# A change to a kernel

A Trainium2 kernel in raw Bass. Each change is traced through the code before it is run; then its result is given, and at the end why.

## The inputs

From the reference program:

~~~python
D_MODEL = 1024
BATCH = 1
SEQ = 256
DEPTH = 1
ATTN_HEADS = 6
ATTN_HEAD_DIM = 64
ATTN_WIDTH = ATTN_HEADS * ATTN_HEAD_DIM
MOBA_BLOCK = 256
MOBA_TOPK = 3
MOBA_QUERY_CHUNK = 64
SSD_HEADS = 6
SSD_HEAD_DIM = 64
SSD_WIDTH = SSD_HEADS * SSD_HEAD_DIM
SSD_GROUPS = 2
SSD_STATE = 128
SSD_CONV = 4
SSD_CHUNK = 128
XBC_WIDTH = SSD_WIDTH + 2 * SSD_GROUPS * SSD_STATE
POOL_WINDOWS = (2, 4, 8, 16)
POOL_GROUPS = len(POOL_WINDOWS)
POOL_GROUP_DIM = 64
POOL_WIDTH = POOL_GROUPS * POOL_GROUP_DIM
MIX_WIDTH = ATTN_WIDTH + SSD_WIDTH + POOL_WIDTH
IN_PROJ_WIDTH = 3 * ATTN_WIDTH + SSD_WIDTH + XBC_WIDTH + SSD_HEADS + POOL_WIDTH
FFN_HIDDEN = ((8 * D_MODEL // 3 + 255) // 256) * 256
NORM_EPS = 1e-6
NEG_INF = -1e30
CTX_LEN = 256
GRID_W = 64
N_HEADS = 8
HEAD_DIM = 64
D_ATTN = N_HEADS * 2 * HEAD_DIM
D_HYENA = D_MODEL
SHORT_CONV = 3
FILTER_EMB = 33
FILTER_ORDER = 64
DECAY_TARGET = 1e-2
FAST_DECAY_PCT = 0.3
SLOW_DECAY_PCT = 1.5
D_FF = 2816
ROPE_THETA = 10000.0
def setup_inputs(seed=0):
    out = dict(first_inputs(seed))
    for name, value in second_inputs(seed + 1).items():
        if name != "x":
            out[name + "_2"] = value
    return out
def setup_inputs(seed=0):
    import zlib
    import numpy as np
    out = dict(_drawn_inputs(seed))
    spreads = {}
    factors = {'conv_b': 3.688,
     'b_ada_2': 3.528,
     'norm_g_2': 4.758,
     'hy_conv_b_2': 8.0,
     'filt_b1_2': 6.502,
     'filt_b2_2': 5.885,
     'filt_b3_2': 4.794,
     'filt_freq_2': 8.0,
     'lambda_k1_2': 8.0,
     'subln_g_2': 8.0}
    for name, (base, spread) in spreads.items():
        noise = np.random.default_rng([zlib.crc32(name.encode()), seed]).standard_normal(out[name].shape)
        drawn = base * np.exp(spread * noise) if base else spread * noise
        out[name] = jnp.asarray(drawn.astype(out[name].dtype))
    for name, factor in factors.items():
        out[name] = (out[name] * factor).astype(out[name].dtype)
    return out
~~~

## The kernel

This version passes the check below. Parts that the changes do not touch are left out, as marked.

~~~python
from contextlib import ExitStack
import numpy as np
import concourse.bass as bass
from concourse import mybir
F32 = mybir.dt.float32
F32R = mybir.dt.float32r
ALU = mybir.AluOpType
ACT = mybir.ActivationFunctionType
AX = mybir.AxisListType
P = 128
D = 1024
KD = D // P
T = 256
# ... lines 14 to 22 left out
HEADS2 = 8
# ... lines 24 to 153 left out
    st = {"in1": stage_slabs("in1", N_IN1 - 1, banks=(0, 1))}
# ... lines 155 to 169 left out
        st[name] = stage_slabs(name, banks=(0, 1))
    for name in ("hy_out", "da_out"):
        st[name] = stage_slabs(name)
# ... lines 173 to 211 left out
def build(nc, d, out):
    st, work, ring = plan()
    with ExitStack() as ctx:
        def keep(name, shape, dt=F32):
            return ctx.enter_context(nc.sbuf_tensor(name, shape, dt))
        def place(at, name, shape, dt=F32):
            with ExitStack() as held:
                if at:
                    held.enter_context(nc.sbuf_tensor(f"below_{name}", [P, at // 4], F32))
                return held.enter_context(nc.sbuf_tensor(name, shape, dt))
        names = {}
        def sem(name):
            if name not in names:
                names[name] = ctx.enter_context(nc.semaphore(name))
            return names[name]
        KB = 1024
# ... lines 228 to 248 left out
        nl = keep("nl", [P, KD, 2 * T], F32R)
        proj = place(0, "proj", [P, KD, 2 * T])
        ygx = place(0, "ygx", [P, 2, D])
        nh = keep("nh", [P, KD, 2 * T], F32R)
        x_, c_ = slice(0, T), slice(T, 2 * T)
# ... lines 254 to 279 left out
        cvec = place(92 * KB, "cvec", [P, KD, T])
# ... lines 281 to 297 left out
        rows_post2 = [place(at * KB, f"rows_post2_{n}", [P, 2, 512]) for n, at in enumerate((88, 100))]
# ... lines 299 to 306 left out
        rot = place(34 * KB, "rot", [P, 2, 2, T])
        p2 = place(34 * KB, "p2", [P, 2, 2, 2 * T])
        otok = place(42 * KB, "otok", [P, 2 * HEADS2, P])
# ... lines 310 to 315 stand in the diff
        yt = place(100 * KB, "yt", [P, 4, T])
        tT = place(50 * KB, "tT", [P, KD, T])
        tda = place(58 * KB, "tda", [P, 4, T])
# ... lines 319 to 324 left out
        def halves(x, n, half):
            r = 4 * n + 2 * half
            return x[:, r:r + 2, c_]
# ... lines 328 to 333 stand in the diff
            if tt < 2:
                return ygx[:, tt, 512 * half:512 * half + 512]
            return ygc[:, tt - 2, :] if half else (ygc0, ygc1)[tt - 2][:, :]
        def part_of(n):
            return (kim if n >= 4 else kre)[:, n % 2, n % 4 // 2 * 512:n % 4 // 2 * 512 + 512]
        ps = ctx.enter_context(nc.psum_tensor("ps", [P, 8, 512], F32))
        def cc(name, n=1):
            return con[:, CC[name]:CC[name] + n]
# ... lines 342 to 344 left out
        ones, ident, tri = cc("ones", P), cc("ident", P), cc("tri", P)
        STAT = 4
        raw_landed = [sem(f"raw_landed{r}") for r in range(RAW)]
        hi_done, lo_done, slab_used = sem("hi_done"), sem("lo_done"), sem("slab_used")
# ... lines 349 to 368 left out
        def _(sp):
            def load_x(half):
                w = slice(4 * half, 4 * half + 4)
                sp.dma_start(xin[:, w, :], d["x"][:, w, :]).then_inc(sem(f"x_landed{half}"), 16)
            load_x(0)
            for g, (kind, x) in enumerate(ring):
# ... lines 375 to 388 left out
            for b, (tt, at, n) in enumerate(OUT_PARTS[:-1]):
                w = slice(at, at + n)
# ... lines 391 to 394 left out
        def _(pool):
# ... lines 396 to 411 left out
            pool.wait_ge(slab_used, 2)
            pool.dma_start(cvec[:, :, :], d["cvec"]).then_inc(sem("c_landed"), 16)
            pool.wait_ge(sem("nh"), since("nh", "mix1") + KD)
            pool.wait_ge(sem("nl"), since("nl", "mix1") + KD)
            pool.wait_ge(sem("sq"), since("sq", "mix1") + KD)
            pool.wait_ge(slab_used, 4)
            pool.dma_start(xr[:, :, :], d["x_rows"]).then_inc(sem("rows_landed"), 16)
            pool.wait_ge(slab_used, 6)
# ... lines 420 to 432 left out
            for g, s in enumerate((pools[0:64, 0, :], pools[64:128, 2, :], pools[0:64, 4, :],
# ... lines 434 to 436 left out
                pool.tensor_tensor(pools[h0:h0 + 64, tl, :], s, u1[h0:h0 + 64, POOL1 + tl, :],
                                   ALU.subtract).then_inc(sem("pool_in_ready"), 1)
# ... lines 439 to 447 left out
            pool.wait_ge(sem("nl"), since("nl", "ffn1") + TURNS["nl"]["ffn1"])
# ... lines 449 to 484 left out
            pool.wait_ge(slab_used, st["up2"][-1].s + 1)
# ... lines 486 to 497 left out
            pool.wait_ge(slab_used, st["down2"][-1].s + 1)
            pool.dma_start(rope[:, :, :], d["rope"]).then_inc(sem("rope_landed"), 16)
            pool.wait_ge(sem("gain_rows_landed"), 96)
            pool.wait_ge(slab_used, st["k2"][0].s + 1)
# ... lines 502 to 516 left out
            for g in range(4):
# ... lines 518 to 525 left out
                if ft:
                    pool.wait_ge(sem("re_summed"), g + 1)
                    pool.wait_ge(sem("yf_ready"), g + 1)
                    for m, y in enumerate((proj, spec_im)):
# ... lines 530 to 532 left out
                        pool.tensor_tensor(high, low, high, ALU.subtract).then_inc(sem("folded"), 1)
            pool.wait_ge(sem("o2_ready"), 2 * HEADS2)
# ... lines 535 to 544 left out
        def _(act):
            act.dma_start(first[:, :], d["params"][:, 0:FIRST]).then_inc(sem("par_landed"), 16)
            def split(s):
# ... lines 548 to 552 left out
                if s >= HL:
                    act.wait_ge(slab_used, s - HL + 1)
                act.activation(hi[:, h, 0:n], raw[:, r, 0:n], ACT.Copy).then_inc(hi_done, 1)
# ... lines 556 to 559 left out
            def up(x):
                q, base = x.j // 2, PAIRS[x.name]
                if x.name != "up2" and x.j % 2 == 0:
                    split(x.s + HL)
                    act.wait_ge(bank_free[x.bank], x.use + 1)
                    act.activation(sg[:, q % 2, 0:T], sg[:, q % 2, 0:T], ACT.Silu,
                                   bias=0.0 if x.name == "up1" else small[:, SHIFT3 + q % 2:SHIFT3 + q % 2 + 1])\
                       .then_inc(sem("gate_open"), 1)
                elif x.j % 2 == 0:
                    if not q:
                        split(x.s + HL)
                    act.wait_ge(slab_used, x.s + 1)
# ... lines 572 to 577 left out
                else:
                    split(x.s + HL)
                    act.wait_ge(bank_free[x.bank], x.use + 1)
                    act.activation(hidden(x, q, 0), gate_tile(x, q), ACT.Copy).then_inc(sem("hh_done"), 1)
# ... lines 582 to 585 left out
            def rounded(m, src, k, cols):
                act.wait_ge(sem("xg"), since("xg", m) + k + 1)
                act.activation(nh[:, k, cols], src[:, k, :], ACT.Identity, bias=shift_of(m, k)).then_inc(sem("nh"), 1)
# ... lines 589 to 593 left out
            def row_root(m, n, parts, squared, col, part, to):
                act.wait_ge(sem("acc"), since("acc", m) + parts)
                act.wait_ge(sem("sq"), since("sq", m) + squared)
                act.activation(small[:, to:to + 1], small[:, col:col + 1], ACT.Sqrt,
                               scale=1.0 / D, bias=small[:, part:part + 1]).then_inc(sem("root"), 1)
            def bank_done(x, b, done):
                if b < 3:
                    act.wait_ge(sem("rows_done"), done + b + 1)
                else:
                    act.wait_ge(slab_used, x.s + 1)
            def pieces_rounded(m, between):
                if m == "pre3":
                    act.wait_ge(slab_used, st["o2"][-1].s + 1)
                    act.activation(nh[:, :, T:T + 2], mod[:, 6 * KD:7 * KD, 0:1].broadcast_to([P, KD, 2]), ACT.Copy)\
                       .then_inc(sem("nh"), 1)
                for n, (bank, k0, kn, tt) in enumerate(PIECES):
                    act.wait_ge(sem("piece_made"), since("piece_made", m) + n + 1)
                    act.activation(nh[:, k0:k0 + kn, tt * P:tt * P + P],
                                   ps[:, bank, 0:kn * P].rearrange("p (k n) -> p k n", k=kn), ACT.Copy)\
                       .then_inc(sem("nh"), 1)
# ... lines 614 to 622 left out
            def root(m, to=None, src=None, bias="eps"):
                act.wait_ge(sem("stat"), since("stat", m) + TURNS["stat"][m])
                act.activation(rtmp[:, :] if to is None else to, ps[:, STAT, 0:T] if src is None else src,
                               ACT.Sqrt, scale=1.0 / D, bias=cc(bias)).then_inc(sem("root"), 1)
            act.wait_ge(sem("dve_step"), 1)
            act.activation(idle[:, 6:7], small[:, 0:1], ACT.Copy)
            act.wait_ge(sem("par_landed"), 16)
            for k in range(KD):
                if k % 4 == 0:
                    act.wait_ge(sem(f"x_landed{k // 4}"), 16)
                act.activation(nh[:, k, x_], xin[:, k, :], ACT.Copy, scale=pc("norm_mix", k))\
                   .then_inc(sem("nh"), 1)
                if k == 3:
# ... lines 636 to 638 left out
                    act.activation(hi[:, 0, 0:512], raw[:, 0, 0:512], ACT.Copy).then_inc(sem("hi_half"), 1)
                    act.activation(hi[:, 0, 512:D], raw[:, 0, 512:D], ACT.Copy).then_inc(hi_done, 1)
# ... lines 641 to 647 left out
            def exps(t):
                for qt, (a, b) in enumerate(((0, 128), (128, 384))):
                    act.wait_ge(sem("nmax_ready"), 2 * t + qt + 1)
                    for h in range(2):
                        o = 4 * t + 2 * qt + h
                        act.activation(prob[:, t % 2, h, a:b], prob[:, t % 2, h, a:b], ACT.Exp,
                                       bias=small[:, 2 + o:3 + o], accum_out=small[:, 14 + o:15 + o])\
                           .then_inc(sem("prob_ready"), 1)
            def v_tokens(t):
                act.wait_ge(sem("vt_ready"), t + 1)
                act.activation(vtok[:, :, t * P:t * P + P],
                               ps[:, VALUES_IN[t], 0:256].rearrange("p (a n) -> p a n", a=2), ACT.Copy)\
                   .then_inc(sem("vtok_copied"), 1)
            def turned(t):
                act.wait_ge(sem("pt_ready"), t + 1)
                act.activation(pT[:, t % 2, :, :], ps[:, 6:8, 0:384], ACT.Copy).then_inc(sem("pt_copied"), 1)
            def mixed_heads(t):
                act.wait_ge(sem("o1_ready"), t + 1)
                act.activation(nh[:, t, c_], ps[:, STAT, 0:T], ACT.Copy).then_inc(sem("o1_hi"), 1)
            for x in st["in1"]:
# ... lines 668 to 674 left out
                elif p > 3:
# ... lines 676 to 679 left out
                if p == 2:
# ... lines 681 to 687 left out
                    act.activation(dtA[0:6, 3, :], dtA[0:6, 3, :], ACT.Ln, bias=cc("one")[0:6, :])\
                       .then_inc(sem("dt_step"), 1)
                if 1 <= p <= 7:
                    j = p - 1
                    act.wait_ge(sem("u1_done"), p + 1)
                    act.activation(cT[:, j, :], u1[:, XBC1 + j, :], ACT.Identity,
                                   scale=pc("conv_w", 21 + j), bias=pc("conv_b", j))\
# ... lines 695 to 706 left out
                if p == 9:
                    act.wait_ge(sem("conv1_done"), 7)
                    for w in (slice(0, NT1), slice(NT1, 7)):
# ... lines 710 to 719 stand in the diff
                    act.activation(btok[:, :, :], ps[:, STAT, 0:256].rearrange("p (g n) -> p g n", g=2),
                                   ACT.Copy).then_inc(sem("btok_copied"), 1)
                    act.wait_ge(sem("seg_ready"), 12)
                    act.activation(seg[:, :, :], seg[:, :, :], ACT.Exp).then_inc(sem("decay1_ready"), 1)
                if p == 13:
                    act.wait_ge(sem("ssd_made"), 4)
                    act.activation(prev[:, :], ps[:, 5, 0:384], ACT.Copy).then_inc(sem("prev_copied"), 1)
                if p == 15:
# ... lines 728 to 730 left out
                    for g in range(2):
                        rows = slice(64 * g, 64 * g + 64)
# ... lines 733 to 736 left out
                if p == 16:
                    prime(3, ACT.Sqrt)
# ... lines 739 to 745 stand in the diff
                if p in (18, 21):
                    mixed_heads((p - 18) // 3)
                if p == 18:
                    for t in range(3):
                        act.wait_ge(sem("ymix_ready"), t + 1)
                        act.activation(nh[:, 3 + t, c_], yssd[:, t, :], ACT.Copy).then_inc(sem("ymix_hi"), 1)
                if p == 19:
                    for t in range(2):
                        act.wait_ge(sem("pool_ready"), 1)
                        act.activation(nh[:, 6 + t, c_], ps[:, 5, t * T:t * T + T], ACT.Copy,
# ... lines 756 to 782 left out
            prime(1, ACT.Silu)
# ... lines 784 to 790 left out
            def sines(n):
                act.wait_ge(sem("sin_arg"), n + 1)
                rows = slice(0, P if n == 2 else 64)
                act.activation(filt3[rows, :], filt[rows, 3, :], ACT.Sin).then_inc(sem("sin_ready"), 1)
            down1 = st["down1"]
            for x in down1[:-2]:
# ... lines 797 to 799 left out
                if x.j == 9:
                    act.wait_ge(sem("rows_turned"), 1)
                    act.activation(gain_cols[0:KD, :], ps[0:KD, 6, 0:P], ACT.Copy).then_inc(sem("rows_copied"), 1)
# ... lines 803 to 806 left out
                if 11 <= x.j < 19:
                    rounded("pre2c", xgc, x.j - 11, c_)
# ... lines 809 to 832 left out
            for k in range(KD):
                act.wait_ge(sem("piece_made"), since("piece_made", "pre2x") + k // 2 + 1)
                act.activation(nh[:, k, x_], ps[:, 4 + k // 2, k % 2 * T:k % 2 * T + T], ACT.Identity,
                               bias=shift_of("pre2x", k)).then_inc(sem("nh"), 1)
            for tt in range(2):
                row_root("pre2x", 2 + tt, 3 + tt, 4 * tt + 3, SQX + 2 * tt + 1, PARTX + 2 + tt, ROOTX + 2 + tt)
            for b in range(4):
                act.wait_ge(sem("rinv"), since("rinv", "pre2x") + 3 + b // 2)
                act.activation(row_piece(b // 2, b % 2), xgf[:, b // 2, b % 2 * 512:b % 2 * 512 + 512], ACT.Copy,
# ... lines 842 to 860 left out
            def operand_pair(m, n, pairs, bank, cols):
                k0, gap = pairs[n]
                act.wait_ge(sem("piece_made"), since("piece_made", m) + n + 1)
                for j in range(2):
                    k = k0 + gap * j
                    act.activation(xv[:, k, :], ps[:, bank, j * T:j * T + T], ACT.Identity, scale=gain_of(m, k),
                                   bias=shift_of(m, k)).then_inc(sem("xg"), 1)
                act.wait_ge(sem("xg"), since("xg", m) + 2 * n + 2)
                act.activation(nh[:, k0:k0 + gap + 1:gap, cols], xv[:, k0:k0 + gap + 1:gap, :], ACT.Copy)\
                   .then_inc(sem("nh"), 1)
            def magnitudes(b):
# ... lines 872 to 878 left out
                elif h:
# ... lines 880 to 887 left out
            for x in down2[:-3]:
# ... lines 889 to 897 left out
                if x.j in (2, 7):
# ... lines 899 to 902 left out
                    act.activation(gain_cols[0:rows, :], ps[0:rows, STAT, 0:P], ACT.Copy)\
# ... lines 904 to 906 left out
            def spectra(n):
                act.wait_ge(sem("kf_ready"), n + 1)
                act.activation(part_of(n), ps[:, SPECTRA_BANKS[n], :], ACT.Copy).then_inc(sem("kf_moved"), 1)
# ... lines 910 to 934 left out
            def conv_middle(x, to, n):
                act.wait_ge(slab_used, x.s + 1)
                j = x.at
                act.activation(to, got(x), ACT.Identity, scale=pc("hy_w", 24 + j), bias=pc("hy_b", j))\
                   .then_inc(sem("conv_mid"), 1)
            for i, x in enumerate(st["mixed"]):
# ... lines 941 to 953 left out
                if 7 <= i <= 10:
                    operand_pair("mod2c", i - 7, PAIRS2C, 6 + i % 2, c_)
            prime(5, ACT.Exp)
            for x in st["k2"]:
# ... lines 958 to 966 stand in the diff
                        act.wait_ge(sem("v_done"), 3 * (x.j // 4) + tt + 1)
                        act.activation(V[:, tt, o:o + 512], ps[:, tt, :], ACT.Copy).then_inc(bank_free[tt], 1)
                    split(x.s + HL)
            def exponentials(r):
# ... lines 971 to 973 left out
                for m in range(2):
                    act.activation(p2[:, r % 2, m, :], ps[:, 4 + m, :], ACT.Exp,
                                   scale=0.125, bias=small[:, 96 + 2 * r + m:97 + 2 * r + m],
                                   accum_out=small[:, 128 + 2 * r + m:129 + 2 * r + m])\
                       .then_inc(sem("prob2_ready"), 1)
            def move_head(r):
                act.wait_ge(sem("pt2_ready"), r + 1)
                act.activation(pT2[r % 2][:, :, :], ps[:, 6, :].rearrange("p (k q) -> p k q", k=4),
                               ACT.Copy).then_inc(sem("pt2_copied"), 1)
            def take_out(r):
                act.wait_ge(sem("o2_ready"), r + 1)
                act.activation(otok[:, r, :], ps[:, 7, 0:P], ACT.Copy,
                               scale=small[:, 160 + 2 * r:161 + 2 * r]).then_inc(sem("otok_ready"), 1)
            def turned_out(j):
                act.wait_ge(sem("ott_ready"), j + 1)
                act.activation(nh[:, j, x_], ps[:, 4 + j % 4, 0:T], ACT.Copy, scale=small[:, 84:85])\
                   .then_inc(sem("o_hi"), 1)
            p = -1
            for name in WOVEN:
                for x in st[name]:
# ... lines 994 to 998 left out
                    if name == "hy_v":
                        if x.j >= 4:
                            act.wait_ge(sem("u_ready"), x.j - 3)
                        elif x.j == 0:
                            act.wait_ge(sem("kernel_folded"), 4)
                        conv_middle(x, cvt[:, x.j % 4, :], None)
                    elif name == "hy_x0":
                        conv_middle(x, x0[:, x.j, :], None)
                    elif name != "hy_out":
                        act.wait_ge(slab_used, x.s + 1)
                        act.wait_ge(sem("yf_ready"), x.j // 2 + 1)
                        act.activation(gT[:, GATE_AT[x.j] + (KD if name == "gate_da" else 0), :], got(x), ACT.Copy)\
# ... lines 1011 to 1013 left out
                    elif p < 32 and p % 2:
                        move_head(p // 2)
                    if p in (8, 9):
                        for g in (2 * p - 16, 2 * p - 15):
                            act.wait_ge(sem("ut_ready"), g + 1)
                            act.activation(ut_half(g // 2, g % 2),
                                           ps[:, 2 + g % 2, :].rearrange("p (a n) -> p a n", a=2), ACT.Copy)\
                               .then_inc(sem("ut_copied"), 1)
                    if p in (32, 33):
                        o = KD * (p - 32)
                        for y in st["gate_hy" if p == 32 else "gate_da"][-2:]:
# ... lines 1025 to 1037 stand in the diff
                    if p == 39:
                        split(x.s + HL)
            def t_rounded(j):
                act.wait_ge(sem("tT_ready"), j + 1)
                act.activation(nh[:, j, c_], tT[:, j, :], ACT.Copy).then_inc(sem("t_hi"), 1)
# ... lines 1043 to 1081 left out
        def _(dve):
# ... lines 1083 to 1090 left out
            def modulation(m, g):
# ... lines 1092 to 1094 left out
                cx, ccx = (cvec[:, 4 * s:4 * s + 4, :].rearrange("p k n -> p (k n)") for s in range(2))
# ... lines 1096 to 1103 left out
            def split(s):
# ... lines 1105 to 1111 left out
                dve.tensor_tensor(lo[:, h, 0:w], raw[:, r, 0:w], hi[:, h, 0:w].bitcast(F32),
                                  ALU.subtract).then_inc(lo_done, 1)
            def got(x):
                return ps[:, x.bank, 0:x.cols]
            def up(x):
# ... lines 1117 to 1121 left out
                if x.name != "up2" and x.j % 2 == 0:
                    dve.wait_ge(slab_used, x.s + 1)
# ... lines 1124 to 1127 left out
                if x.name == "up3" and x.j % 2:
                    dve.wait_ge(slab_used, x.s + 1)
# ... lines 1130 to 1136 left out
                elif x.j % 2:
# ... lines 1138 to 1142 left out
                    dve.wait_ge(slab_used, x.s + 1)
# ... lines 1144 to 1147 left out
                if x.j % 2:
                    dve.wait_ge(sem("hh_done"), base + q + 1)
                    dve.tensor_tensor(hidden(x, q, 1), gate_tile(x, q), hidden(x, q, 0).bitcast(F32),
                                      ALU.subtract).then_inc(sem("hl_done"), 1)
# ... lines 1152 to 1154 left out
            def remainder(m, src, k, cols):
                dve.wait_ge(sem("nh"), since("nh", m) + k + 1)
                dve.scalar_tensor_tensor(nl[:, k, cols], src[:, k, :], shift_of(m, k), nh[:, k, cols].bitcast(F32),
                                         ALU.add, ALU.subtract).then_inc(sem("nl"), 1)
# ... lines 1159 to 1167 left out
            def bank_done(x, b, done):
                if b < 3:
                    dve.wait_ge(sem("rows_done"), done + b + 1)
                else:
                    dve.wait_ge(slab_used, x.s + 1)
# ... lines 1173 to 1187 left out
            def piece_remainders(m):
                first = since("nh", m)
                if m == "pre3":
                    first += 1
                    dve.wait_ge(sem("nh"), first)
                    dve.tensor_tensor(nl[:, :, T:T + 2], mod[:, 6 * KD:7 * KD, 0:1].broadcast_to([P, KD, 2]),
                                      nh[:, :, T:T + 2].bitcast(F32), ALU.subtract).then_inc(sem("nl"), 1)
                for n, (bank, k0, kn, tt) in enumerate(PIECES):
                    tk = slice(tt * P, tt * P + P)
                    dve.wait_ge(sem("nh"), first + n + 1)
                    dve.tensor_tensor(nl[:, k0:k0 + kn, tk],
                                      ps[:, bank, 0:kn * P].rearrange("p (k n) -> p k n", k=kn),
                                      nh[:, k0:k0 + kn, tk].bitcast(F32), ALU.subtract).then_inc(sem("nl"), 1)
# ... lines 1201 to 1212 left out
            for k in range(KD):
                if k % 4 == 0:
                    dve.wait_ge(sem(f"x_landed{k // 4}"), 16)
                dve.wait_ge(sem("nh"), since("nh", "mix1") + k + 1)
                dve.scalar_tensor_tensor(nl[:, k, x_], xin[:, k, :], pc("norm_mix", k),
                                         nh[:, k, x_].bitcast(F32), ALU.mult, ALU.subtract)\
                   .then_inc(sem("nl"), 1)
                if k == 3:
                    for made, done, w in ((sem("hi_half"), sem("lo_half"), slice(0, 512)),
# ... lines 1222 to 1234 left out
            def take_in(x):
                dve.wait_ge(slab_used, x.s + 1)
# ... lines 1237 to 1258 left out
            def normalized(t):
# ... lines 1260 to 1262 left out
                for qt, (a, b) in enumerate(((0, 128), (128, 384))):
                    w = o + 12 + 2 * qt
# ... lines 1265 to 1267 left out
            def head_remainder(t):
                dve.wait_ge(sem("o1_hi"), t + 1)
                dve.tensor_tensor(nl[:, t, c_], ps[:, STAT, 0:T], nh[:, t, c_].bitcast(F32), ALU.subtract)\
# ... lines 1271 to 1276 left out
            def segments(j0, j1):
                for j in range(j0, j1):
                    ch, h = j // 6, j % 6
                    dve.scalar_tensor_tensor(seg[:, j, :], ps[:, (2, 3, 6)[j // 4], (j % 4) * P:(j % 4) * P + P],
                                             small[:, 40 + 6 * ch + h:41 + 6 * ch + h], cc("maskT", P),
                                             ALU.subtract, ALU.add).then_inc(sem("seg_ready"), 1)
            for x in st["in1"]:
# ... lines 1284 to 1286 left out
                if p == 6:
# ... lines 1288 to 1290 left out
                    dve.tensor_tensor(small[:, 64:70], small[:, 52:58], small[:, 40:46], ALU.subtract)\
# ... lines 1292 to 1298 left out
                elif p > 3:
# ... lines 1300 to 1325 left out
                if p == 7:
                    dve.wait_ge(sem("lam_exp"), 1)
                    k = step(dve.tensor_tensor(small[:, 85:86], small[:, 83:84], small[:, 82:83], ALU.subtract))
                    after(k)
                    step(dve.tensor_scalar(small[:, 86:87], small[:, 85:86], LAM_INIT, None, ALU.subtract))
# ... lines 1331 to 1354 left out
                if p == 12:
                    dve.wait_ge(sem("ssd_made"), 3)
                    dve.wait_ge(sem("decay1_ready"), 1)
                    for j in range(4):
                        dve.tensor_tensor(seg[:, 3 * j:3 * j + 3, :], seg[:, 3 * j:3 * j + 3, :],
                                          ps[:, 7, j * P:j * P + P].unsqueeze(1).broadcast_to([P, 3, P]),
# ... lines 1361 to 1367 stand in the diff
                                                 ALU.mult, ALU.add).then_inc(sem("y1_taken"), 1)
                    dve.wait_ge(sem("y1_taken"), 3)
                    dve.tensor_tensor(yssd[:, :, :], yssd[:, :, :], u1[:, Z1:Z1 + 3, :], ALU.mult)\
                       .then_inc(sem("gated_ready"), 1)
# ... lines 1372 to 1378 stand in the diff
                        ins = dve.scalar_tensor_tensor(yssd[a:b, t, :], yssd[a:b, t, :],
                                                       pc("ssd_norm", t)[a:b, :], yrg[a:b, g, :],
                                                       ALU.mult, ALU.mult)
# ... lines 1382 to 1387 left out
                if p == 18:
                    for t in range(3):
# ... lines 1390 to 1392 left out
                        dve.tensor_tensor(nl[:, 3 + t, c_], yssd[:, t, :], nh[:, 3 + t, c_].bitcast(F32),
                                          ALU.subtract).then_inc(sem("ymix_lo"), 1)
                if p == 19:
                    dve.wait_ge(sem("pool_hi"), 2)
                    for t in range(2):
                        dve.scalar_tensor_tensor(nl[:, 6 + t, c_], ps[:, 5, t * T:t * T + T],
                                                 pc("pool_scale", t), nh[:, 6 + t, c_].bitcast(F32),
                                                 ALU.mult, ALU.subtract).then_inc(sem("pool_lo"), 1)
# ... lines 1401 to 1418 left out
            part("ffn1", SQ1 + 2, 3, PART1 + 1)
            split(x.s + HL)
# ... lines 1421 to 1427 stand in the diff
            c1 = float(np.float32(6.28125))
            c2 = float(np.float32(two_pi - c1))
            c3 = float(two_pi - c1 - c2)
            magic = 1.5 * 2.0 ** 23
            def angles(l):
                dve.wait_ge(sem("filt_pre"), l + 1)
                rows = slice(0, P if l == 2 else 64)
# ... lines 1435 to 1438 left out
                after(step(dve.tensor_scalar(t, t, magic, None, ALU.subtract)))
# ... lines 1440 to 1444 left out
            for x in st["down1"][:-2]:
# ... lines 1446 to 1461 left out
                if 12 <= x.j < 20:
                    remainder("pre2c", xgc, x.j - 12, c_)
# ... lines 1464 to 1500 left out
            for k in range(KD):
                dve.wait_ge(sem("nh"), since("nh", "pre2x") + (k | 1) + 1)
                dve.scalar_tensor_tensor(nl[:, k, x_], ps[:, 4 + k // 2, k % 2 * T:k % 2 * T + T],
                                         shift_of("pre2x", k), nh[:, k, x_].bitcast(F32), ALU.add, ALU.subtract)\
                   .then_inc(sem("nl"), 1)
# ... lines 1506 to 1555 left out
            def pair_remainder(m, n, pairs, cols):
                k0, gap = pairs[n]
                dve.wait_ge(sem("nh"), since("nh", m) + n + 1)
                dve.tensor_tensor(nl[:, k0:k0 + gap + 1:gap, cols], xv[:, k0:k0 + gap + 1:gap, :],
                                  nh[:, k0:k0 + gap + 1:gap, cols].bitcast(F32), ALU.subtract).then_inc(sem("nl"), 1)
# ... lines 1561 to 1622 left out
            def rotated(x):
                base = 0 if x.name == "q2" else 8
                dve.wait_ge(slab_used, x.s + 1)
# ... lines 1626 to 1635 left out
                to = kT if x.name == "k2" else qT
                dve.wait_ge(bank_free[x.bank], x.use + 1)
                dve.tensor_tensor(to[:, x.j, x_], same, part, ALU.add).then_inc(sem("rot_done"), 1)
            dve.wait_ge(sem("rope_landed"), 16)
            for i, x in enumerate(st["mixed"]):
# ... lines 1641 to 1649 left out
                if 8 <= i <= 11:
                    pair_remainder("mod2c", i - 8, PAIRS2C, c_)
            for x in st["k2"]:
                split(x.s + HL)
# ... lines 1654 to 1659 stand in the diff
                    for tt in (2, 3):
                        if tt == 2:
                            dve.wait_ge(sem("v_done"), 3 * (x.j // 4) + 3)
                        else:
# ... lines 1664 to 1669 stand in the diff
                if r:
                    dve.wait_ge(sem("pmix_ready"), r)
                o, inv = 128 + 2 * r, 160 + 2 * r
# ... lines 1673 to 1684 left out
            def largest(r):
                dve.wait_ge(sem("s2_ready"), r + 1)
# ... lines 1687 to 1690 left out
            def spectrum(g):
                half, ft = g // 2, g % 2
                pair = "p (a n) -> p a n"
                w = slice(half * 512, half * 512 + 512)
                kr, ki = kre[:, ft, w].rearrange(pair, a=2), kim[:, ft, w].rearrange(pair, a=2)
                ur, ui = (ps[:, 2 + n, :].rearrange(pair, a=2) for n in range(2))
# ... lines 1697 to 1708 left out
            def convolved(j):
                a, b = yt[:, j % 2, :], yt[:, 2 + j % 2, :]
                if j >= 2:
                    dve.wait_ge(sem("yhy_ready"), j - 1)
# ... lines 1713 to 1717 left out
                dve.tensor_tensor(x0[:, j, :], b, x0[:, j, :], ALU.mult).then_inc(sem("yhy_ready"), 1)
            def epilogue(x):
                if x.name == "hy_v":
                    outer_taps(x, cvt[:, x.j % 4, :], KD + x.j + 1)
                elif x.name == "hy_x0":
                    outer_taps(x, x0[:, x.j, :], 2 * KD + x.j + 1)
                elif x.name == "hy_out":
                    dve.wait_ge(slab_used, x.s + 1)
# ... lines 1726 to 1728 left out
            def out_remainder(j):
                dve.wait_ge(sem("o_hi"), j + 1)
                dve.scalar_tensor_tensor(nl[:, j, x_], ps[:, 4 + j % 4, 0:T], small[:, 84:85],
                                         nh[:, j, x_].bitcast(F32), ALU.mult, ALU.subtract)\
# ... lines 1733 to 1735 left out
            for name in WOVEN:
                for x in st[name]:
# ... lines 1738 to 1753 left out
                        mix_maps(p // 2)
                    if p == 39:
# ... lines 1756 to 1761 stand in the diff
                        epilogue(x)
                    if 3 <= p <= 33 and p % 2:
                        square_sum((p - 3) // 2)
                    if p in (28, 30):
                        w = slice(2 * p - 56, 2 * p - 52)
                        dve.wait_ge(sem("yhy_hi"), 1)
# ... lines 1768 to 1774 stand in the diff
                                          ALU.mult).then_inc(sem("otok_scaled"), 1)
                    if 36 <= p < 39:
                        out_remainder(2 * (p - 36))
                        out_remainder(2 * (p - 36) + 1)
            def t_remainder(j):
                dve.wait_ge(sem("t_hi"), j + 1)
                dve.tensor_tensor(nl[:, j, c_], tT[:, j, :], nh[:, j, c_].bitcast(F32),
                                  ALU.subtract).then_inc(sem("t_lo"), 1)
            dve.wait_ge(sem("gates_ready"), 2)
            for x in st["da_out"]:
                dve.wait_ge(slab_used, x.s + 1)
# ... lines 1786 to 1848 left out
            for at in (512, 768):
                w = slice(at, at + 256)
# ... lines 1851 to 1854 left out
        def _(pe):
# ... lines 1856 to 1860 left out
            def products(x, k, x_hi, x_lo, first, last):
                h, wk, o = x.s % HL, slice(k * P, k * P + P), ps[:, x.bank, 0:x.cols]
# ... lines 1863 to 1867 left out
            def dense(x, cols=x_, ready=None, between=None, order=tuple(range(KD))):
                begin(x)
                for n, k in enumerate(order):
                    if between and n == KD - 1:
                        between()
                    if ready in TURNS["nl"]:
                        if n % 2 == 0:
                            pe.wait_ge(sem("nl"), since("nl", ready) + n // 2 + 1)
# ... lines 1876 to 1878 left out
                m.then_inc(slab_used, 1)
# ... lines 1880 to 1884 left out
            def dense_token_major(x):
# ... lines 1886 to 1898 left out
                m.then_inc(slab_used, 1)
# ... lines 1900 to 1914 left out
            def row_slab(x, operand, ready=None, put=bank_products, free=None):
# ... lines 1916 to 1926 left out
                m.then_inc(slab_used, 1)
            def row_tail(slabs, operand, ready=None, put=bank_products, between=None):
                for b in range(4):
                    for x in slabs:
# ... lines 1931 to 1935 left out
                        if b == 3:
                            m.then_inc(slab_used, 1)
# ... lines 1938 to 1971 left out
            def fed(st_up, m):
                for x in st_up:
                    begin(x)
                    for k in range(KD):
                        if x.j == 0 and k % 2 == 0:
                            pe.wait_ge(sem("nl"), since("nl", m) + PIECES_OF_PAIR[k // 2] + (m == "pre3"))
                        o = products(x, k, nh[:, k, 0:x.cols], nl[:, k, 0:x.cols], k == 0, k == KD - 1)
                    o.then_inc(slab_used, 1)
# ... lines 1980 to 2034 left out
            def first_slab(x):
                o = ps[:, x.bank, x_]
                for half in range(2):
# ... lines 2038 to 2042 left out
                    for k in range(4 * half, 4 * half + 4):
                        wk = slice(k * P, k * P + P)
                        pe.wait_ge(sem("nl"), since("nl", "mix1") + k + 1)
# ... lines 2046 to 2053 left out
                m.then_inc(slab_used, 1)
            for x in st["in1"]:
                p = x.j
                if p > 1:
# ... lines 2058 to 2062 left out
                    for k in range(KD):
                        m = products(x, k, nh[:, k, x_], nl[:, k, x_], k == 0, k == KD - 1)
                    m.then_inc(slab_used, 1)
                else:
                    first_slab(x)
                if p == 2:
                    pe.wait_ge(sem("con_landed"), 16)
                    pe.wait_ge(sem("dt_by_vector"), 2)
                    mm(ps[0:N_DT, 0, T:2 * T], cc("fold", N_DT), dt_quarters[:, :], start=True, stop=True)\
# ... lines 2072 to 2086 left out
                if p == 6:
                    pe.wait_ge(sem("dtok_copied"), 1)
                    dA = small[:, 160:184].rearrange("p (c n) -> p c n", c=2)[:, :, 6:12]
                    for which, left in enumerate((tri, ones)):
# ... lines 2091 to 2115 left out
                if p == 11:
                    pe.wait_ge(sem("xdt_ready"), 2)
                    for ch in range(2):
                        for g in range(2):
                            w, at = slice(ch * P, ch * P + P), (2 * ch + g) * P
# ... lines 2121 to 2133 left out
                if p == 14:
# ... lines 2135 to 2137 left out
                    for h in range(HEADS1):
                        t, a = h // 2, 64 * (h % 2)
                        w = slice(64 * h, 64 * h + 64)
# ... lines 2141 to 2156 left out
                    if p == 17:
                        pe.wait_ge(sem("y1_taken"), 3)
                    turn_probs((p - 17) // 3)
# ... lines 2160 to 2166 stand in the diff
                if p == 20:
                    pe.wait_ge(sem("o1_lo"), 1)
                    turn_values(1)
# ... lines 2170 to 2173 left out
            def out_ready(k):
                if k >= 6:
                    pe.wait_ge(sem("pool_lo"), k - 5)
                elif k >= 3:
# ... lines 2178 to 2185 left out
            for x in st["out1"][:-2]:
                row_slab(x, normed(c_), out_ready, free=out_free if x.first else None)
# ... lines 2188 to 2191 left out
            row_tail(st["out1"][-2:], normed(c_), out_ready)
# ... lines 2193 to 2232 left out
            pe.wait_ge(sem("nl"), since("nl", "pre2c") + KD)
            early = st["up2"][:3]
            for x in early:
                begin(x)
                for k in range(KD):
                    half_product(x, k, c_)
# ... lines 2239 to 2244 left out
            for n, k in LACED:
                if n == 0:
                    pe.wait_ge(sem("nl"), since("nl", "pre2x") + k + 1)
                m = half_product(early[n], k, x_)
                if k == KD - 1:
                    m.then_inc(slab_used, 1)
            for x in st["up2"][3:]:
                dense(x, slice(0, 2 * T))
            def filter_block(b):
# ... lines 2254 to 2261 left out
                for n in range(2):
                    rows = slice(64 * n, 64 * n + 64)
# ... lines 2264 to 2306 left out
            def kernel_spectrum(n):
# ... lines 2308 to 2311 left out
                elif n >= 2:
# ... lines 2313 to 2322 left out
            for i, x in enumerate(st["mixed"]):
# ... lines 2324 to 2333 left out
            for x in st["k2"]:
                dense(x, slice(0, 2 * T), "mod2c" if x.j == 0 else None)
            for x in st["v2"]:
                dense_token_major(x)
            pe.wait_ge(sem("rot_done"), 16)
            def scores2(r):
# ... lines 2340 to 2349 stand in the diff
                if r:
                    pe.wait_ge(sem("pt2_copied"), r)
                for kt in range(4):
# ... lines 2353 to 2355 left out
            def values2(r):
# ... lines 2357 to 2360 left out
                else:
                    for tt in range(4):
                        pe.wait_ge(bank_free[tt], st["v2"][-1].uses[tt] + 1)
# ... lines 2364 to 2386 left out
            def inverse(j):
# ... lines 2388 to 2390 left out
                if j >= 2:
                    pe.wait_ge(sem("yhy_ready"), j - 1)
# ... lines 2393 to 2399 left out
            def turn_out(j):
# ... lines 2401 to 2403 left out
                for qt in range(2):
                    o = pe.transpose(ps[:, 4 + j % 4, qt * P:qt * P + P], otok[:, 2 * j + qt, :], ident)
                o.then_inc(sem("ott_ready"), 1)
            p = -1
            for name in WOVEN:
                for x in st[name]:
# ... lines 2410 to 2414 left out
                    dense(x, c_ if name == "hy_out" else x_)
                    if 2 <= p <= 32 and p % 2 == 0:
                        values2(p // 2 - 1)
                    elif p < 32 and p % 2:
# ... lines 2419 to 2433 left out
            for x in st["o2"][:-2]:
                row_slab(x, normed(c_), t_ready)
            row_tail(st["o2"][-2:], normed(c_), t_ready)
# ... lines 2437 to 2454 left out
def kernel(**inputs):
# ... lines 2456 to 2497 left out
    arrays = dict(
        x=tokens(g["x"][0]), ctx=tokens(g["ctx_2"][0]), x_rows=rows(g["x"][0]), ctx_rows=rows(g["ctx_2"][0]),
        norm_rows=np.stack([g["norm_ffn"][0], g["norm_final"].reshape(-1)]), params=params, pool_w=pool_w,
        cvec=np.tile(np.stack([g["c_2"][0], g["c_ctx_2"]]).reshape(1, KD, T), (P, 1, 1)),
# ... lines 2502 to 2517 left out
~~~

## The check

Each version is built for the chip and then run in the instruction-level simulator with its race detector on. The run must end, and the outputs must be finite and agree with the reference within bounds. A version can fail by a data race, a semaphore race, a deadlock, NaN or inf, wrong values, a read of memory that it has not written, or a refusal by the build. The simulator fills memory that was never written with NaN and refuses most reads of bytes that still belong to an earlier tile.

## Change 1, to the kernel above

~~~diff
--- before.py
+++ after.py
@@ -310,6 +310,8 @@
         qT = place(50 * KB, "qT", [P, KD, T])
         kT = place(58 * KB, "kT", [P, KD, 2 * T])
         V = place(74 * KB, "V", [P, 4, D])
+        head0 = place(42 * KB, "head0", [P, 6, T], F32R)
+        head7 = place(0, "head7", [P, 6, T], F32R)
         pT2 = [place(at * KB, f"pT2_{n}", [P, 4, P]) for n, at in enumerate((90, 104))]
         dft = place(92 * KB, "dft_s", [P, 16, P])
         cvt = place(100 * KB, "cvt", [P, 4, T])
@@ -328,6 +330,14 @@
         def ut_half(n, half):
             r = 4 * n + 2 * half
             return ut[:, r:r + 2, :]
+        def head_parts(h):
+            if h in (0, HEADS2 - 1):
+                t = head7 if h else head0
+                return t[:, 0:2, :], t[:, 2:4, :], t[:, 4, :], t[:, 5, :]
+            w, n = slice(2 * (h % 2), 2 * (h % 2) + 2), 4 + h % 2
+            return nh[:, w, c_], nl[:, w, c_], nh[:, n, c_], nl[:, n, c_]
+        def keys_of(h):
+            return kT[:, h, :].rearrange("p (a n) -> p a n", a=2)
         def row_piece(tt, half):
             return (xr if tt < 2 else xc)[:, tt % 2, 512 * half:512 * half + 512]
         def yg_piece(tt, half):
@@ -710,10 +720,10 @@
                         act.activation(cT[:, w, :], cT[:, w, :], ACT.Silu).then_inc(sem("cT_ready"), 1)
                 if p == 10:
                     act.wait_ge(sem("c_landed"), 16)
-                    act.activation(cvec[:, :, :], cvec[:, :, :], ACT.Silu).then_inc(sem("c_ready"), 1)
+                    act.activation(cvec[:, :, :], cvec[:, :, :], ACT.Silu).then_inc(sem("silu_done"), 1)
                     act.wait_ge(sem("u1_done"), Z1 + 3)
                     act.activation(u1[:, Z1:Z1 + 3, :], u1[:, Z1:Z1 + 3, :], ACT.Silu)\
-                       .then_inc(sem("z_ready"), 1)
+                       .then_inc(sem("silu_done"), 1)
                     prime(2, ACT.Exp)
                 if p == 11:
                     act.wait_ge(sem("ssd_made"), 2)
@@ -739,7 +749,7 @@
                 if p == 17:
                     act.wait_ge(sem("ystat_ready"), 1)
                     act.activation(yroot[:, :, :], streams(ps[:, 5, :]), ACT.Sqrt, scale=1.0 / 192,
-                                   bias=cc("eps")).then_inc(sem("yroot_ready"), 1)
+                                   bias=cc("eps")).then_inc(sem("root_ready"), 1)
                     prime(2, ACT.Exp)
                 if p in (17, 20):
                     turned((p - 17) // 3)
@@ -958,9 +968,23 @@
                 split(x.s + HL)
                 act.wait_ge(slab_used, x.s + 1)
                 act.activation(kT[:, x.j, c_], ps[:, x.bank, c_], ACT.Copy).then_inc(sem("k_ctx_done"), 1)
+            def head_rounded(h):
+                if h == HEADS2 - 1:
+                    act.wait_ge(sem("yhy_ready"), 6)
+                elif h >= 3:
+                    act.wait_ge(sem("s2_ready"), 2 * h - 2)
+                elif h:
+                    act.wait_ge(slab_used, st["v2"][-1].s + 1)
+                else:
+                    act.wait_ge(sem("rot_done"), 16)
+                k_hi, _, q_hi, _ = head_parts(h)
+                act.activation(k_hi, keys_of(h), ACT.Copy).then_inc(sem("head_hi"), 1)
+                act.activation(q_hi, qT[:, h, :], ACT.Copy).then_inc(sem("head_hi"), 1)
             for x in st["v2"]:
                 if x.j % 4 != 3:
                     split(x.s + HL)
+                    if x.j == 1:
+                        head_rounded(0)
                 else:
                     o = 512 * (x.j // 4)
                     for tt in range(2):
@@ -1025,13 +1049,15 @@
                             act.wait_ge(bank_free[y.bank], y.use + 1)
                         act.activation(gT[:, o:o + KD, :], gT[:, o:o + KD, :], ACT.Sigmoid)\
                            .then_inc(sem("gates_ready"), 1)
+                    if p < 28 and p % 4 == 1:
+                        head_rounded((p + 3) // 4)
                     if p == 27:
                         act.wait_ge(sem("yhy_ready"), KD)
                         act.activation(nh[:, :, c_], x0[:, :, :], ACT.Copy).then_inc(sem("yhy_hi"), 1)
                     if p == 34:
                         act.wait_ge(sem("oss_ready"), 2 * HEADS2)
                         act.activation(small[:, 208:224], small[:, 192:208], ACT.Sqrt, scale=1.0 / P,
-                                       bias=cc("eps")).then_inc(sem("oroot_ready"), 1)
+                                       bias=cc("eps")).then_inc(sem("root_ready"), 1)
                     if p >= 36:
                         turned_out(2 * (p - 36))
                         turned_out(2 * (p - 36) + 1)
@@ -1361,7 +1387,7 @@
                                           ALU.mult).then_inc(sem("m_ready"), 1)
                 if p == 14:
                     dve.wait_ge(sem("ssd_made"), 5)
-                    dve.wait_ge(sem("z_ready"), 1)
+                    dve.wait_ge(sem("silu_done"), 2)
                     for t in range(3):
                         dve.scalar_tensor_tensor(yssd[:, t, :], cT[:, t, :], pc("d_skip", t),
                                                  ps[:, 6 + t // 2, (t % 2) * T:(t % 2) * T + T],
@@ -1372,7 +1398,7 @@
                 if p in (16, 18):
                     normalized((p - 16) // 2)
                 if p == 17:
-                    dve.wait_ge(sem("yroot_ready"), 1)
+                    dve.wait_ge(sem("root_ready"), 1)
                     after(step(dve.reciprocal(yrg[:, :, :], yroot[:, :, :])))
                     dve.wait_ge(sem("gated_ready"), 1)
                     for t, a, b, g in ((0, 0, 128, 0), (1, 0, 64, 0), (1, 64, 128, 1), (2, 0, 128, 1)):
@@ -1421,7 +1447,7 @@
             diagonal("ffn1", 1, 0, INV1)
             row_inverse("ffn1", 1, ROOT1 + 1, INV1 + 1)
             diagonal("ffn1", 2, 1, INV1 + 1)
-            dve.wait_ge(sem("c_ready"), 1)
+            dve.wait_ge(sem("silu_done"), 1)
             for x in st["up1"]:
                 up(x)
             two_pi = 2.0 * np.pi
@@ -1654,6 +1680,12 @@
                 rotated(x)
             knorm = small[:, 240:248]
             nlam = small[:, 86:87]
+            def head_remainder2(h):
+                k_hi, k_lo, q_hi, q_lo = head_parts(h)
+                dve.wait_ge(sem("head_hi"), 2 * h + 1)
+                dve.tensor_tensor(k_lo, keys_of(h), k_hi.bitcast(F32), ALU.subtract).then_inc(sem("head_lo"), 1)
+                dve.wait_ge(sem("head_hi"), 2 * h + 2)
+                dve.tensor_tensor(q_lo, qT[:, h, :], q_hi.bitcast(F32), ALU.subtract).then_inc(sem("head_lo"), 1)
             for x in st["v2"]:
                 if x.j % 4 == 3:
                     o = 512 * (x.j // 4)
@@ -1664,6 +1696,8 @@
                             dve.wait_ge(slab_used, x.s + 1)
                         dve.tensor_copy(V[:, tt, o:o + 512], ps[:, tt, :]).then_inc(bank_free[tt], 1)
                 split(x.s + HL)
+                if x.j == 2:
+                    head_remainder2(0)
             def mix_maps(r):
                 a, b = p2[:, r % 2, 0, :], p2[:, r % 2, 1, :]
                 dve.wait_ge(sem("prob2_ready"), 2 * r + 2)
@@ -1756,6 +1790,8 @@
                         out_remainder(6)
                         out_remainder(7)
                     split(x.s + HL)
+                    if p < 28 and p % 4 == 2:
+                        head_remainder2((p + 2) // 4)
                     if p < 32 and p % 2:
                         late = x
                     else:
@@ -1768,7 +1804,7 @@
                         dve.tensor_tensor(nl[:, w, c_], x0[:, w, :], nh[:, w, c_].bitcast(F32),
                                           ALU.subtract).then_inc(sem("yhy_lo"), 1)
                     if p == 34:
-                        dve.wait_ge(sem("oroot_ready"), 1)
+                        dve.wait_ge(sem("root_ready"), 2)
                         after(step(dve.reciprocal(small[:, 144:160], small[:, 208:224])))
                         dve.tensor_tensor(otok[:, :, :], otok[:, :, :],
                                           small[:, 144:160].unsqueeze(2).broadcast_to([P, 2 * HEADS2, P]),
@@ -2160,7 +2196,7 @@
                 if p == 18:
                     pe.wait_ge(sem("pool_in_ready"), 4)
                     pe.wait_ge(sem("pools_landed"), 32)
-                    pe.wait_ge(sem("yroot_ready"), 1)
+                    pe.wait_ge(sem("root_ready"), 1)
                     for t in range(2):
                         o = mm(ps[:, 5, t * T:t * T + T], poolw[:, t, :], pools[:, t, :], start=True, stop=True)
                     o.then_inc(sem("pool_ready"), 1)
@@ -2340,10 +2376,12 @@
                 h, qt = r // 2, r % 2
                 if r:
                     pe.wait_ge(sem("prob2_ready"), 2 * r)
-                for m in range(2):
-                    a = 64 * m
-                    o = mm(ps[:, 4 + m, :], qT[a:a + 64, h, qt * P:qt * P + P],
-                           kT[a:a + 64, h, :], start=True, stop=True)
+                pe.wait_ge(sem("head_lo"), 2 * h + 2)
+                k_hi, k_lo, q_hi, q_lo = head_parts(h)
+                for n, (q, k) in enumerate(((q_hi, k_hi), (q_lo, k_hi), (q_hi, k_lo))):
+                    for m in range(2):
+                        a = slice(64 * m, 64 * m + 64)
+                        o = mm(ps[:, 4 + m, :], q[a, qt * P:qt * P + P], k[a, :, :], start=n == 0, stop=n == 2)
                 o.then_inc(sem("s2_ready"), 1)
             def turn2(r):
                 pe.wait_ge(sem("pmix_ready"), r + 1)
~~~

### Trace

1. The hunks in order.
- Placement: `head0` at 42 KB and `head7` at 0, each [P,6,T] F32R, 6 KiB.
- Helpers: `head_parts` puts heads 1 to 6 in `nh`/`nl` columns `c_`. `keys_of` views `kT`.
- ACT: `c_ready` and `z_ready` become `silu_done`; `yroot_ready` and `oroot_ready` become `root_ready`.
- ACT: `head_rounded(h)` runs in v2 at j=1 and at woven p=1,5,...,25, and increments `head_hi`.
- DVE: the matching waits change. `head_remainder2` runs in v2 at j=2 and at p=2,6,...,26, and increments `head_lo`.
- PE: the `pool_ready` block waits on `root_ready`. `scores2` does three F32R products into banks 4 and 5.

2. Are the merged semaphores sound? `silu_done` goes to 1 at the cvec Silu and 2 at the z Silu, both on ACT, a strict FIFO. At p=14 DVE waits for 2, which needs both. The later wait for 1, before up1, comes after the wait for 2 on the same engine, so it is already met. `root_ready` is 1 at in1 p=17 and 2 at woven p=34. DVE and PE wait for 1, and DVE later waits for 2. Each threshold is met by one fixed set of increments. Any further wait on an old name would lie in lines left out. Four names go and four come (`silu_done`, `root_ready`, `head_hi`, `head_lo`), so the number of semaphores is unchanged.

3. Can the head handshake deadlock? `head_rounded(0)` waits for `rot_done` 16, which DVE raises in `rotated`, ahead of its v2 loop. Head h raises `head_hi` to 2h+1 and 2h+2, and `head_remainder2(h)` waits for exactly those and raises `head_lo` to 2h+2. `scores2` waits for 2h+2. For h=1: ACT at p=1, DVE at p=2, scores r=2 around p=4. For h=3: ACT at p=9 waits for `s2_ready` 4, i.e. r=3 finished. For h=7: ACT at p=25 and DVE at p=26, with scores due around p=28. The `yhy_ready` 6 wait depends on DVE positions left out, but ACT itself needs 8 at p=27. No cycle shows.

4. Are the matmul operands legal? q is [64,128] F32R and k is [64,2,256] F32R, 512 columns, one bank. Both start at partition 0 or 64. The rounded values come from ACT copies into F32R tiles, and the remainders from DVE subtractions into F32R tiles. The two open accumulation groups are in different banks, 4 and 5. n=0 starts and n=2 stops each one. The dropped lo·lo term is small. The numerics hold.

5. Does `head0` collide with `otok` or `p2`? `p2` is 34 to 42 KB, `head0` 42 to 48 KB, `otok` 42 to 50 KB. `take_out(0)` writes otok row 0 after `o2_ready` 1, that is, after `values2(0)` in PE's p=2 trip. `scores2(1)` must have read `head0` by then. Its call site is left out, though `values2` runs after the `dense` of p=2. Matmuls complete in program order, so a `scores2(1)` placed ahead of that is safe. Other occupants of 42 to 48 KB during v2 are in lines left out. The same applies to `head7` at 0 to 6 KB.

6. Who else owns `nh[:, :, c_]` during the woven slabs? `place` opens its tensor in an inner ExitStack and releases it on return. The printed sequence is `nl = keep(...)`, `proj = place(0, "proj", [P, KD, 2 * T])`, `ygx = place(0, ...)`, `nh = keep("nh", [P, KD, 2 * T], F32R)`. With offset 0 at the same stack top, `proj` starts where `nh` starts, and both are 8*512*4 = 16 KiB. So `proj` is the same bytes as `nh`.

7. Is `proj` live then? Pool, in `for g in range(4)`, under `if ft`, waits for `re_summed` and `yf_ready` g+1, takes `for m, y in enumerate((proj, spec_im))` and does `pool.tensor_tensor(high, low, high, ALU.subtract)`. So the product spectrum lies in `proj`. `halves` gives the layout: `r = 4 * n + 2 * half` and `x[:, r:r + 2, c_]`. Two frequency tiles times 1024 channels fill rows 0 to 7 of columns `c_`. The other half, `x_`, is the operand of `dense(x, ... x_)` through p=31, which agrees with `c_` being the spectrum's place. In the old code the columns were idle from the end of v2 until the spectrum, and then were taken at p=27 by `act.activation(nh[:, :, c_], x0...)`, after `yhy_ready` KD.

8. When is the spectrum live in slab positions? `ut_copied` is raised on ACT at p=8 and 9, so `spectrum(g)` starts after that. If WOVEN is hy_v, hy_x0, gate_hy, gate_da, hy_out at eight slabs each, the gates start at p=16, and their copy waits for `yf_ready` `x.j // 2 + 1`, 1 to 4. The inverse products read the spectrum until `yhy_ready` reaches 8, before p=27. The life is thus roughly p=10 to p=26.

9. Walk the heads over it.
- Heads 1 and 2 (ACT p=1, 5) precede it, though head 2 is read by PE until r=5, around p=10.
- Head 3 is written at p=9 into `nh` rows 2, 3 and 5, and read by scores r=6 and 7, around p=12 to 14.
- Head 4 is written at p=13 into rows 0, 1 and 4.
- Head 5 follows at p=17 into rows 2, 3 and 5, and head 6 at p=21 into rows 0, 1 and 4.

The spectrum uses rows 0 to 7 within that span, so the two sets of bytes overlap in both directions.

10. Does any wait separate them? For h from 3 to 6 `head_rounded` waits only for `s2_ready` 2h-2, which concerns PE's scores and not the spectrum, the fold or the inverse. At p=13 ACT has had no `yf_ready` wait, while Pool writes the halves and folds them on its own queue. The spectrum's writes, for their part, got no new wait for the scores that read heads 3 and 4: the diff adds none in `spectrum` or in Pool's fold. The engines run independently unless a semaphore joins them, as the Trainium skill's architecture page says. Some pairs may be ordered through `s2_ready` or `ut_copied` chains, but not all of them.

11. Does `nl` share the fault? `spec_im` is declared in lines left out, so this stays open. `nh` alone is enough.

12. Weighing. The semaphore merges, the handshake and the operand rules close. The finding is that head parts in `nh[:, 0:6, c_]` lie on the spectrum held in `proj`, live from about p=10 to p=26, with no semaphore between ACT's writes and DVE, Pool and PE's accesses. Values would be destroyed as well, but the race detector should meet the unordered accesses before the outputs are compared. The forecast is a data race, with wrong values as the alternative.

Verdict before the run: it fails with a data race (chance of passing: 14 in 100).

### Result

The version read memory that it had not written, or went out of bounds.

~~~text
RuntimeError: Attempt to read data for sbuf tensor nh (id: 29) accessed memory that's potentially conflicting with
  - proj (line 221, 
~~~

## Trying a fix

Steps 6 to 10 found this: `nh` (id 29) and `proj` share bytes; line 221 is the return in `place`, and the message is cut after it. Later heads need bytes that attention alone owns: finished rows of `qT` and `kT`, with remainders in place. `head7` can go there too.

~~~diff
--- before.py
+++ after.py
@@ -312,5 +312,6 @@
         V = place(74 * KB, "V", [P, 4, D])
         head0 = place(42 * KB, "head0", [P, 6, T], F32R)
-        head7 = place(0, "head7", [P, 6, T], F32R)
+        head_q = place(50 * KB, "head_q", [P, KD, T], F32R)
+        head_k = place(58 * KB, "head_k", [P, 2 * KD, T], F32R)
         pT2 = [place(at * KB, f"pT2_{n}", [P, 4, P]) for n, at in enumerate((90, 104))]
         dft = place(92 * KB, "dft_s", [P, 16, P])
@@ -332,9 +333,10 @@
             return ut[:, r:r + 2, :]
         def head_parts(h):
-            if h in (0, HEADS2 - 1):
-                t = head7 if h else head0
-                return t[:, 0:2, :], t[:, 2:4, :], t[:, 4, :], t[:, 5, :]
-            w, n = slice(2 * (h % 2), 2 * (h % 2) + 2), 4 + h % 2
-            return nh[:, w, c_], nl[:, w, c_], nh[:, n, c_], nl[:, n, c_]
+            if h == 0:
+                return head0[:, 0:2, :], head0[:, 2:4, :], head0[:, 4, :], head0[:, 5, :]
+            if h == 1:
+                return nh[:, 2:4, c_], nl[:, 2:4, c_], nh[:, 5, c_], nl[:, 5, c_]
+            return (head_k[:, 2 * h - 4:2 * h - 2, :], head_k[:, 2 * h:2 * h + 2, :],
+                    head_q[:, h - 2, :], head_q[:, h, :])
         def keys_of(h):
             return kT[:, h, :].rearrange("p (a n) -> p a n", a=2)
@@ -970,7 +972,5 @@
                 act.activation(kT[:, x.j, c_], ps[:, x.bank, c_], ACT.Copy).then_inc(sem("k_ctx_done"), 1)
             def head_rounded(h):
-                if h == HEADS2 - 1:
-                    act.wait_ge(sem("yhy_ready"), 6)
-                elif h >= 3:
+                if h >= 2:
                     act.wait_ge(sem("s2_ready"), 2 * h - 2)
                 elif h:
~~~

From head 2 on, rounded parts take row h-2, whose last readers `s2_ready` 2h-2 covers; remainders overwrite row h once `head_hi` shows ACT has read it. The new tiles add no bytes. Head 1 stays in `nh`, likely read before the spectrum is written. Risks are a left-out tile or reader on early `qT` or `kT` rows, the in-place subtraction through another tile's name, and a later fault that the stop hid. Chance of passing: 70 in 100.

The patched version passed the check.

The run confirms that these places pass the check; the patched version was not run on a chip. The patch cures the fault and keeps the three products. It gives up `head7` and its `yhy_ready` wait, which no run showed faulty. "attention alone owns" is false: `tT` and `tda` are placed over those bytes too. That head 1 in `nh` and `nl` is read before the spectrum is written was a guess, because the lines that would show it are left out; the run met no fault there. As printed, the message does not name the reading instruction, so which head met `proj` is not shown.

## Why change 1 failed

The deciding rule is the check's: most reads of bytes that still belong to another tile are refused, and this one was. Two names placed over one range may take turns, byte by byte: the last read of a value must come before a write through the other name replaces it. The patch does this with `kT` and `head_k`, row by row. Before the change, the printed woven loop wrote `nh`'s `c_` columns only at p = 27, after `yhy_ready` KD.

A chip would be harmed as well: one buffer cannot hold both values, and engines are ordered only by semaphores.

The trace in hindsight. The cause was reached in steps 6 to 10; step 12 went wrong. "the race detector should meet the unordered accesses before the outputs are compared" weighed a race only against wrong values. It left out the refusal of a read of another tile's bytes, which the check's own text prints. Its "with no semaphore between ACT's writes and DVE, Pool and PE's accesses" also says too much: DVE does not access `proj`, and in the slab order of step 8, ACT waits for `yf_ready` in the gate slabs before it writes heads 5 and 6. The run reported no race, so step 10's "but not all of them" stays unproven.

Step 7's "the product spectrum lies in `proj`" fits the fold loop and `halves`, but no printed line passes `proj` to `halves`; it is a likely reading. Step 8's slab order is marked as conditional, yet step 9 uses its span as settled.

Step 5 left `head0` against `otok` open. The patched version keeps `head0` at 42 KB and passes, so that overlap did no harm in the run. Step 11's question about `nl` stays open for heads 2 to 6: in the patched version head 1 alone of the heads has parts there.

To carry over. When a change parks data in idle columns of a buffer, list every name placed over those bytes and its live span. If two of those spans meet on the same bytes, reckon with the simulator's refusal of the stale-owner read as well as with a race.
